# A change to a kernel

A Trainium2 kernel in Tile. Each change is traced through the code before it is run; then its result is given, and at the end why.

## The inputs

From the reference program:

~~~python
D_MODEL = 1024
BATCH = 1
SEQ = 256
DEPTH = 1
CONV_CH = D_MODEL // 2
CONV_K = 31
CONV_GROUPS = 8
POOL_CH = D_MODEL // 2
POOL_WINDOWS = (2, 4, 8, 16)
N_POOL_GROUPS = len(POOL_WINDOWS)
POOL_GROUP_CH = POOL_CH // N_POOL_GROUPS
POOL_GROUP_OUT = D_MODEL // N_POOL_GROUPS
N_BRANCH = 2
COL_A_VAL = CONV_CH
COL_A_GATE = 2 * CONV_CH
COL_POOL = 2 * CONV_CH + POOL_CH
COL_GATE_A = COL_POOL + D_MODEL
IN_COLS = COL_POOL + N_BRANCH * D_MODEL
D_FF = ((8 * D_MODEL // 3 + 127) // 128) * 128
FFN_K = 3
ALPHA = (2.0 * DEPTH) ** 0.25
BETA = (8.0 * DEPTH) ** -0.25
LN_EPS = 1e-5
N_MOD = 6
DEPTH_2 = 2
N_MIXERS = 3
GDN_DK = 128
GDN_DV = 128
GDN_HEADS = D_MODEL // GDN_DK
GDN_CONV = 4
GDN_CHUNK = 64
GDN_QK = GDN_HEADS * GDN_DK
GDN_V = GDN_HEADS * GDN_DV
GDN_IN = 2 * GDN_QK + 2 * GDN_V + 2 * GDN_HEADS
MOBA_DH = 128
MOBA_HEADS = D_MODEL // MOBA_DH
MOBA_BLOCK = 256
MOBA_TOPK = 3
MOBA_QBLOCK = 16
ROPE_THETA = 500000.0
ROPE_DIMS = MOBA_DH // 4
RET_DK = 256
def setup_inputs(seed=0):
    out = dict(first_inputs(seed))
    for name, value in second_inputs(seed + 1).items():
        if name != "x":
            out[name + "_2"] = value
    return out
def setup_inputs(seed=0):
    import zlib
    import numpy as np
    out = dict(_drawn_inputs(seed))
    spreads = {}
    factors = {'b_ada': 8.0,
     'b_dw_a': 8.0,
     'ln_a_g': 8.0,
     'ln_a_b': 49.013,
     'pool_scale': 8.0,
     'b_dw_f': 8.0,
     'a_norm_g_2': 22.712}
    for name, (base, spread) in spreads.items():
        noise = np.random.default_rng([zlib.crc32(name.encode()), seed]).standard_normal(out[name].shape)
        drawn = base * np.exp(spread * noise) if base else spread * noise
        out[name] = jnp.asarray(drawn.astype(out[name].dtype))
    for name, factor in factors.items():
        out[name] = (out[name] * factor).astype(out[name].dtype)
    return out
~~~

## The kernel

This version passes the check below. Parts that the changes do not touch are left out, as marked.

~~~python
from contextlib import ExitStack
import numpy as np
import concourse.bass as bass
import concourse.tile as tile
from concourse import mybir
from concourse._compat import with_exitstack
F32 = mybir.dt.float32
F32R = mybir.dt.float32r
AF = mybir.ActivationFunctionType
OP = mybir.AluOpType
PSUM = bass.MemoryType.PSUM
S = 256
D = 1024
KT = D // 128
CONV_K = 31
POOL_WINDOWS = (2, 4, 8, 16)
ALPHA = 2.0 ** 0.25
ALPHA2 = 4.0 ** 0.25
DFF = 2816
FT = DFF // 128
NH = 8
LN_EPS = 1e-5
NORM_EPS = 1e-6
BIG = 1e30
C_ID, C_U, C_US, C_NM, C_CS = 0, 128, 256, 384, 512
C_PW = C_CS + 512
C_W = C_PW + 3
C_BAND = C_W
C_ALL = C_BAND + 4 * 384
# ... lines 30 to 55 left out
    def __init__(self, parts, a, b, kind, axis=None, rows=128):
        self.parts, self.a, self.b, self.kind, self.rows = parts, a, b, kind, rows
        self.subs = [Sub(self, i, axis) for i in range(2 if axis else 1)]
        self.loaded = False
class Sub:
    def __init__(self, chunk, i, axis):
        self.chunk, self.i, self.axis = chunk, i, axis
        self.split = self.done = False
class Stream:
    def __init__(self, nc, ctx, tc, chunks, R, H, LA):
        self.nc, self.ch, self.R, self.H, self.LA = nc, chunks, R, H, LA
        self.raw_p = ctx.enter_context(tc.tile_pool(name="raw", bufs=R))
        self.hi_p = ctx.enter_context(tc.tile_pool(name="whi", bufs=H))
        self.lo_p = ctx.enter_context(tc.tile_pool(name="wlo", bufs=H))
        self.subs = [u for c in chunks for u in c.subs]
        self.ssub = [(i, u) for i, u in enumerate(self.subs) if u.chunk.kind == "s"]
        self.pos = self.nl = self.ns = 0
        self.hold_split = True
    def _load(self, c):
        c.raw = self.raw_p.tile([128, 2048], F32, tag="raw", name="raw")
        c.view = c.raw[:, 0:c.a * c.b].rearrange("p (a b) -> p a b", a=c.a)
        for sl, src in c.parts:
            self.nc.sync.dma_start(c.view if sl is None else c.view[:, :, sl], src)
        c.loaded = True
    def _split(self, u):
        c = u.chunk
        na, nb = c.a, c.b
        raw = c.view
# ... lines 84 to 89 left out
        hi = self.hi_p.tile([128, 1024], F32R, tag="whi", name="whi")
        lo = self.lo_p.tile([128, 1024], F32R, tag="wlo", name="wlo")
# ... lines 92 to 96 left out
    def pump(self):
        while True:
            go = False
            if self.nl < len(self.ch):
                j = self.nl - self.R
                if j < 0 or all(u.split or u.done for u in self.ch[j].subs):
                    self._load(self.ch[self.nl])
                    self.nl += 1
                    go = True
            if self.ns < len(self.ssub):
                i, u = self.ssub[self.ns]
                j = self.ns - self.H
                if u.chunk.loaded and i <= self.pos + self.LA and (j < 0 or self.ssub[j][1].done):
                    self._split(u)
                    self.ns += 1
                    go = True
            if not go:
                return
    def next(self):
        self.pump()
        u = self.subs[self.pos]
        assert u.chunk.loaded and (u.chunk.kind != "s" or u.split), (self.pos, u.chunk.kind)
        self.pos += 1
        return u
    def done(self, u):
        u.done = True
        self.pump()
class Side:
    def __init__(self):
        self.tasks = []
    def add(self, gen):
        self.tasks.append([gen, 1])
    def tick(self):
        for t in list(self.tasks):
            t[1] -= 1
            if t[1] <= 0:
                try:
                    t[1] = next(t[0]) or 1
                except StopIteration:
                    self.tasks.remove(t)
    def drain(self):
        while self.tasks:
            self.tick()
class HL:
    def __init__(self, pairs, per):
        self.pairs, self.per = pairs, per
    def _at(self, w, kt, n):
        t = self.pairs[kt // self.per][w]
        i = kt % self.per
        return t[:, i, :] if n == 1 else t[:, i:i + n, :]
    def h(self, kt, n=1):
        return self._at(0, kt, n)
    def l(self, kt, n=1):
        return self._at(1, kt, n)
@with_exitstack
def model_kernel(ctx, tc, a, R=3, H=6, LA=4):
    nc = tc.nc
    v_, s_, g_, t_ = nc.vector, nc.scalar, nc.gpsimd, nc.tensor
    ctx.enter_context(tc.manual_schedule())
    chunks = []
    def wsrc(w, r0, nk, c0, n):
        return w[r0:r0 + nk * 128, c0:c0 + n].rearrange("(k p) n -> p k n", p=128)
    def add(kind, w, r0, nk, c0, n, axis=None):
        chunks.append(Chunk([(None, wsrc(w, r0, nk, c0, n))], nk, n, kind, axis))
    def add_T(w, c0, kind="s"):
        add(kind, w, 0, KT, c0, 256, "n")
    def add_N(w, nchunk, kind="s"):
        for j in range(nchunk):
            add(kind, w, j * 256, 2, 0, D, "k")
    def add_N512(w, c0, c1):
        for kk in range(2):
            chunks.append(Chunk([(slice(0, 256), wsrc(w, kk * 512, 4, c0, 256)),
                                 (slice(256, 512), wsrc(w, kk * 512, 4, c1, 256))] if c1 != c0 + 256 else
                                [(None, wsrc(w, kk * 512, 4, c0, 512))], 4, 512, "s", "k"))
    w_ada, w_in = a["w_ada"][0], a["w_in"][0]
    def ffn_chunks(w13, w2):
        add_N512(w13, 0, DFF)
        for j in range(1, 11):
            add_T(w13, j * 256)
            add_T(w13, DFF + j * 256)
        add_N(w2, 11)
    for j in range(6, 14):
        add_T(w_in, j * 256, "f")
    for j in range(2):
        add("f", a["w_pw_a"][0], 0, 4, j * 512, 512, "n")
    chunks.append(Chunk([(None, a["w_pool"][0].rearrange("g p n -> p g n"))], 4, 256, "f", "k"))
    add_N(a["w_out"][0], 4, "f")
    ffn_chunks(a["w_up"][0], a["w_down"][0])
    aw = a["a_w_in_2"][0]
    add_N512(aw, 3 * D, 3 * D + 256)
    add("s", aw, 0, KT, 4096, 16)
    for j in range(4):
        add_T(aw, j * 256)
        add_T(aw, D + j * 256)
    for j in range(4):
        add_T(aw, 2 * D + j * 256)
    add_N512(aw, 3 * D + 512, 3 * D + 768)
    add_N(a["a_w_out_2"][0], 4)
    ffn_chunks(a["f_w13_2"][0], a["f_w2_2"][0])
    bq = a["b_w_qkv_2"][0]
    add_N512(bq, 2 * D, 2 * D + 256)
    for j in range(4):
        add_T(bq, j * 256)
        add_T(bq, D + j * 256)
    add_N512(bq, 2 * D + 512, 2 * D + 768)
    add_N(a["b_w_out_2"][0], 4)
    ffn_chunks(a["f_w13_2"][1], a["f_w2_2"][1])
    const = ctx.enter_context(tc.tile_pool(name="const", bufs=1))
    xp = ctx.enter_context(tc.tile_pool(name="xp", bufs=1))
    gbp = ctx.enter_context(tc.tile_pool(name="gbp", bufs=1))
    hhp = ctx.enter_context(tc.tile_pool(name="hhp", bufs=1))
    sm = ctx.enter_context(tc.tile_pool(name="sm", bufs=4))
    psA = ctx.enter_context(tc.tile_pool(name="psA", bufs=4, space=PSUM))
    psB = ctx.enter_context(tc.tile_pool(name="psB", bufs=4, space=PSUM))
    def bank_a(name="acc"):
        return psA.tile([128, 512], F32, tag="acc", name=name)
    def bank_b(name="pb"):
        return psB.tile([128, 512], F32, tag="pb", name=name)
    ct = const.tile([128, C_W], F32, name="ct")
    cT = const.tile([128, 8], F32, name="cT")
    x = xp.tile([128, 2, D], F32, name="x")
    ident = ct[:, C_ID:C_ID + 128]
    U = ct[:, C_U:C_U + 128]
    US = ct[:, C_US:C_US + 128]
    NM = ct[:, C_NM:C_NM + 128]
    mhalf = ct[:, C_PW:C_PW + 1]
    phalf = ct[:, C_PW + 1:C_PW + 2]
    pm16 = ct[:, C_PW + 2:C_PW + 3]
    ones = const.tile([128, 128], F32, name="ones")
    cols = const.tile([128, 3 * 128 + 96], F32, name="cols")
    modT = const.tile([128, 48], F32, name="modT")
    b_adaT = cols[:, 0:48]
    b_dwaT = cols[:, 48:52]
    lnagT = cols[:, 52:56]
    lnabT = cols[:, 56:60]
    pscT = cols[:, 60:68]
    b_dwfT = cols[:, 68:112]
    w_dwaT = cols[:, 128:252].rearrange("p (j c) -> p j c", c=4)
    aconvT = cols[:, 384:480].rearrange("p (j c) -> p j c", c=24)
    def wdwf_col(j, t):
        r = j * 44 + t
        return cols[:, 252 + r - 128:253 + r - 128] if r >= 128 else cols[:, 256 + r:257 + r]
    W = Stream(nc, ctx, tc, chunks, R, H, LA)
    side = Side()
    tick = side.tick
    GB = {}
    def load_gb(key, gsrc, bsrc):
        gt = gbp.tile([128, D], F32, tag="g", name="gt")
        bt = gbp.tile([128, D], F32, tag="b", name="bt")
        nc.sync.dma_start(gt, gsrc.partition_broadcast(128))
        nc.sync.dma_start(bt, bsrc.partition_broadcast(128))
        GB[key] = (gt, bt)
    ROW = {}
    def ada_fold(jobs):
        for k in range(KT):
            for acc, ts in jobs:
                w = ts[k // 4][:, k % 4, :]
                if k == 0:
                    v_.tensor_scalar(acc, w, cT[:, 0:1], None, op0=OP.mult)
                else:
                    v_.scalar_tensor_tensor(acc, w, cT[:, k:k + 1], acc, OP.mult, OP.add)
    def ada_cols(acc, n, t, plus):
        pb = bank_b("mod")
        for i in range(n):
            t_.matmul(pb[:, i:i + 1], acc[:, i * 128:(i + 1) * 128], ones[:, 0:1], start=True, stop=True)
        if plus:
            v_.scalar_tensor_tensor(modT[:, t:t + n], pb[:, 0:n], 1.0, b_adaT[:, t:t + n], OP.add, OP.add)
        else:
            v_.tensor_add(modT[:, t:t + n], pb[:, 0:n], b_adaT[:, t:t + n])
    def ada_row_start(m, pool):
        ROW[m] = pool.tile([128, D], F32, tag="row", name="row", bufs=1)
        nc.sync.dma_start(ROW[m], a["b_ada"][0][m * D:(m + 1) * D].partition_broadcast(128))
    def ada_row(acc, m, j):
        pb = bank_b("row")
        t_.matmul(pb[:, 0:256], ones, acc, start=True, stop=True)
        sl = slice(j * 256, (j + 1) * 256)
        v_.tensor_add(ROW[m][:, sl], pb[:, 0:256], ROW[m][:, sl])
    def rstd_of(mv):
        v_.tensor_scalar(mv[:, 2:3], mv[:, 1:2], LN_EPS, None, op0=OP.add)
        g_.tensor_tensor(mv[:, 3:4], mv[:, 2:3], mhalf, OP.pow)
        return mv[:, 0:1], mv[:, 3:4]
    def ln_stats(y):
        st = sm.tile([128, 2, 6], F32, tag="st", name="st")
        for b in range(2):
            v_.bn_stats(st[:, b, :], y[:, b * 512:(b + 1) * 512])
        mv = sm.tile([128, 4], F32, tag="mv", name="mv")
        v_.bn_aggr(mv[:, 0:2], st)
        return rstd_of(mv)
    def h_tiles():
        return HL([(hhp.tile([128, KT, 256], F32R, tag="hh", name="hh"),
                    hhp.tile([128, KT, 256], F32R, tag="hl", name="hl"))], KT)
    def hl_write(dh, dl, src):
        s_.activation(dh, src, AF.Copy)
        v_.tensor_sub(dl, src, dh.bitcast(F32))
    def to_T(src, half, out, mod=None, pool=None):
        ts = slice(half * 128, (half + 1) * 128)
        for b in range(2):
# ... lines 294 to 298 left out
            if mod is not None:
                sc, sh = mod
                full = pool.tile([128, 4, 128], F32, tag="full", name="full", bufs=1)
# ... lines 302 to 307 left out
    def mm_T(out, wh, wl, n0, X, nk):
        for k in range(nk):
            w1, w2 = wh[:, k, n0:n0 + 128], wl[:, k, n0:n0 + 128]
            t_.matmul(out, w1, X.h(k), start=(k == 0), stop=False)
            t_.matmul(out, w1, X.l(k), start=False, stop=False)
            t_.matmul(out, w2, X.h(k), start=False, stop=(k == nk - 1))
    def mm_Tf(out, w, n0, X, nk):
        for k in range(nk):
            t_.matmul(out, w[:, k, n0:n0 + 128], X[:, k, :], start=(k == 0), stop=(k == nk - 1))
    def pair_T(X, f32=False):
        pb = bank_b()
        for i in range(2):
            u = W.next()
            o = pb[:, i * 256:(i + 1) * 256]
            if f32:
                mm_Tf(o, u.chunk.view, i * 128, X, KT)
            else:
                mm_T(o, u.wh, u.wl, 0, X, KT)
            W.done(u)
            tick()
        return pb
    def mm_N(out, wh, wl, X, kt, half, first, last):
        ts = slice(half * 128, (half + 1) * 128)
        lh, ll = X.h(kt)[:, ts], X.l(kt)[:, ts]
        t_.matmul(out, lh, wh, start=first, stop=False)
        t_.matmul(out, lh, wl, start=False, stop=False)
        t_.matmul(out, ll, wh, start=False, stop=last)
    def stage_N(X, nk, tail, part1, part2, f32=False, before=None):
        acc = [[bank_a() for _ in range(2)] for _ in range(2)]
        def step(u, kt, half, b):
            sl = slice(b * 512, (b + 1) * 512)
            o = acc[half][b]
            if f32:
                t_.matmul(o, X[:, kt, half * 128:(half + 1) * 128], u.chunk.view[:, u.i, sl],
                          start=(kt == 0), stop=(kt == nk - 1))
            else:
                mm_N(o, u.wh[:, 0, sl], u.wl[:, 0, sl], X, kt, half, kt == 0, kt == nk - 1)
        for kt in range(nk - tail):
            if before and kt in before:
                before[kt]()
            u = W.next()
            for half in range(2):
                for b in range(2):
                    step(u, kt, half, b)
                if half == 0:
                    tick()
            W.done(u)
            tick()
        side.drain()
        held = [None] * tail
        for b in range(2):
            for i in range(tail):
                if b == 0:
                    held[i] = W.next()
                step(held[i], nk - tail + i, 0, b)
        part1(0, acc[0])
        for b in range(2):
            for i in range(tail):
                step(held[i], nk - tail + i, 1, b)
                if b == 1:
                    W.done(held[i])
        part2(0)
        part1(1, acc[1])
        return lambda: part2(1)
    def group_N512(X, mid, evict, mid2=None):
        us = []
        accs = [bank_a("n0"), bank_a("n1")]
        for half in range(2):
            for g in range(4):
                if half == 0:
                    us.append(W.next())
                u = us[g]
                for k in range(2):
                    kt = g * 2 + k
                    mm_N(accs[half], u.wh[:, k, :], u.wl[:, k, :], X, kt, half, kt == 0, kt == KT - 1)
                if half == 1:
                    W.done(u)
                if g == 1 or half == 1:
                    tick()
            if half == 0:
                evict(0, accs[0])
                if mid:
                    mid()
            else:
                evict(1, accs[1])
    def ln_affine(half, gb, mean, rstd):
        g, bt = GB[gb]
        xs = x[:, half, :]
        for b in range(2):
            sl = slice(b * 512, (b + 1) * 512)
            v_.scalar_tensor_tensor(xs[:, sl], xs[:, sl], mean, g[:, sl], OP.subtract, OP.mult)
        for b in range(2):
            sl = slice(b * 512, (b + 1) * 512)
            v_.scalar_tensor_tensor(xs[:, sl], xs[:, sl], rstd, bt[:, sl], OP.mult, OP.add)
    def res_part1(half, acc, gb, alpha, row=None, pool=None):
        xs = x[:, half, :]
        st = sm.tile([128, 2, 6], F32, tag="st", name="st")
        for b in range(2):
            sl = slice(b * 512, (b + 1) * 512)
            src = acc[b]
            if row is not None:
                src = pool.tile([128, 512], F32, tag="gm", name="gm", bufs=1)
                v_.tensor_mul(src, acc[b], row[:, sl])
            v_.scalar_tensor_tensor(xs[:, sl], xs[:, sl], alpha, src, OP.mult, OP.add)
            v_.bn_stats(st[:, b, :], xs[:, sl])
        mv = sm.tile([128, 4], F32, tag="mv", name="mv")
        v_.bn_aggr(mv[:, 0:2], st)
        mean, rstd = rstd_of(mv)
        ln_affine(half, gb, mean, rstd)
    with tc.tile_pool(name="blk1", bufs=1) as b1:
        with tc.tile_pool(name="pro", bufs=1) as pro:
            crow = pro.tile([8, 128], F32, name="crow")
            nc.sync.dma_start(crow, a["c"].rearrange("o (r p) -> (o r) p", p=128))
            nc.sync.dma_start(ct[:, C_ID:C_ID + 128], a["table"][:, C_ID:C_ID + 128])
            nc.sync.dma_start(ct[:, C_PW:C_W], a["table"][:, C_PW:C_W])
            for half in range(2):
                nc.sync.dma_start(x[:, half, :], a["x"][0, half * 128:(half + 1) * 128, :])
            rows = pro.tile([128, 3, 128], F32, name="rows")
            arow = pro.tile([96, 128], F32, name="arow")
            g_.memset(ones, 1.0)
            g_.memset(rows, 0.0)
            def put_rows(src, r0, n, at, col):
                nc.sync.dma_start(rows[at:at + n, col, :], src[r0:r0 + n])
            r2 = lambda ap: ap.rearrange("r (t p) -> (r t) p", p=128)
            wdwf = r2(a["w_dw_f"][0])
            badar = pro.tile([48, 128], F32, name="badar")
            nc.sync.dma_start(badar, r2(a["b_ada"]))
            adaK, winK = {}, {}
            def load_K(kt):
                t = W.raw_p.tile([128, 8, 256], F32, tag="raw", name="adak")
                for i, m in enumerate((1, 0)):
                    nc.sync.dma_start(t[:, :, i * 128:(i + 1) * 128], wsrc(w_ada, 0, KT, m * D + kt * 128, 128))
                w1 = W.hi_p.tile([128, 1024], F32, tag="whi", name="wk1")
                nc.sync.dma_start(w1, w_in[kt * 128:(kt + 1) * 128, 0:1024])
                w2 = W.lo_p.tile([128, 512], F32, tag="wlo", name="wk2")
                nc.sync.dma_start(w2, w_in[kt * 128:(kt + 1) * 128, 1024:1536])
                adaK[kt], winK[kt] = t, (w1, w2)
# ... lines 445 to 451 left out
            xnT = hhp.tile([128, KT, 256], F32, tag="hl", name="xnT")
            hF = hhp.tile([128, KT, 256], F32, tag="hh", name="hF")
            for half in range(2):
                mean, rstd = ln_stats(x[:, half, :])
                y = b1.tile([128, D], F32, tag="y", name="y", bufs=1)
# ... lines 457 to 466 left out
            def mod_a(kt):
                acc = b1.tile([128, 256], F32, tag="ada", name="acc", bufs=3)
                for k in range(KT):
                    for i in range(2):
                        o, w = acc[:, i * 128:(i + 1) * 128], adaK[kt][:, k, i * 128:(i + 1) * 128]
                        if k == 0:
                            v_.tensor_scalar(o, w, cT[:, 0:1], None, op0=OP.mult)
                        else:
                            v_.scalar_tensor_tensor(o, w, cT[:, k:k + 1], o, OP.mult, OP.add)
                return acc
            def mod_b(kt, acc):
                pb = bank_b("mod")
                for i in range(2):
                    t_.matmul(pb[:, i:i + 1], acc[:, i * 128:(i + 1) * 128], ones[:, 0:1], start=True, stop=True)
                v_.scalar_tensor_tensor(modT[:, 8 + kt:9 + kt], pb[:, 0:1], 1.0, b_adaT[:, 8 + kt:9 + kt], OP.add, OP.add)
                v_.tensor_add(modT[:, kt:kt + 1], pb[:, 1:2], b_adaT[:, kt:kt + 1])
                v_.tensor_scalar(hF[:, kt, :], xnT[:, kt, :], modT[:, 8 + kt:9 + kt], modT[:, kt:kt + 1], OP.mult, OP.add)
            mod_b(0, mod_a(0))
            for kt in range(KT):
# ... lines 486 to 493 left out
                for n, nt in enumerate(order):
                    if n == 4 and acc is not None:
                        mod_b(kt + 1, acc)
                    t_.matmul(kb[n // 2][:, (n % 2) * 256:(n % 2 + 1) * 256], w1[:, nt * 128:(nt + 1) * 128], hF[:, kt, :],
                              start=(kt == 0 and n % 2 == 0), stop=(kt == KT - 1), skip_group_check=True)
                if kt == 4:
# ... lines 500 to 509 left out
                    band = pro.tile([128, 4, 384], F32, name="band")
                    nc.sync.dma_start(band, a["table"][:, C_BAND:C_ALL].rearrange("p (g t) -> p g t", g=4))
            def p2(pb):
                return pb.rearrange("p (i t) -> p i t", i=2)
            va = pro.tile([128, 4, 30 + S], F32, tag="t1", name="va")
            uN = pro.tile([128, 2, 512], F32, tag="t2", name="uN")
            g_.memset(va[:, :, 0:30], 0.0)
            pr = bank_b()
            for i in range(3):
# ... lines 519 to 521 left out
            sg = pro.tile([128, 4, 256], F32, tag="cv", name="sg")
# ... lines 523 to 527 left out
            cv = pro.tile([128, 4, 256], F32, tag="cv2", name="cv")
            pf = pro.tile([128, 4, 256], F32, tag="t3", name="pf")
            sga = pro.tile([128, 8, 256], F32, name="sga")
            sgb = pro.tile([128, 8, 256], F32, name="sgb")
            sq = pro.tile([128, 4, 256], F32, name="sq")
            wm = pro.tile([128, 128], F32, name="wm")
            g_.memset(wm, 1.0 / 512)
            st = {}
            def pool_gen():
                for g in range(4):
                    if g % 2 == 0:
                        yield 1
                        pb = bank_b("band")
                    o = (g % 2) * 256
                    us = slice(g * 128, (g + 1) * 128)
                    t_.matmul(pb[:, o:o + 256], uN[:, 0, us], band[:, g, 0:256], start=True, stop=False)
                    t_.matmul(pb[:, o + 128:o + 256], uN[:, 1, us], band[:, g, 256:384], start=False, stop=True)
                    if g % 2 == 1:
                        s_.activation(pf[:, g - 1:g + 1, :], p2(pb), AF.Copy)
            def conv_gen():
# ... lines 548 to 568 left out
                rs = pro.tile([128, 256], F32, name="rs")
                v_.tensor_scalar(rs, pv[:, 0:256], LN_EPS, None, op0=OP.add)
                s_.activation(rs, rs, AF.Sqrt)
                rr = pro.tile([128, 256], F32, name="rr")
# ... lines 573 to 579 left out
            def ada_load(m, j):
                ts = []
                for i, (p, tag) in enumerate(((W.hi_p, "whi"), (W.lo_p, "wlo"))):
                    t = p.tile([128, 4, 256], F32, tag=tag, name="adat")
                    g_.dma_start(t, wsrc(w_ada, i * 512, 4, m * D + j * 256, 256))
                    ts.append(t)
                adat[m, j] = ts
            jobs = [(2, j) for j in range(4)] + [(4, j) for j in range(4)] + [(3, j) for j in range(4)]
            def ada_gen():
                for n in range(0, len(jobs), 2):
                    js = [(b1.tile([128, 256], F32, tag="ada", name="acc", bufs=3), adat.pop(jobs[n + i])) for i in range(2)]
# ... lines 591 to 610 left out
            mg = [pro.tile([128, 4, 256], F32, tag="t1", name="mg0"), pro.tile([128, 4, 256], F32, tag="cv", name="mg1")]
            for q in range(4):
# ... lines 613 to 616 left out
                W.done(u)
                tick()
                d = sga[:, 2 * q:2 * q + 2, :]
                v_.tensor_mul(d, d, p2(pb))
            for half in range(2):
# ... lines 622 to 634 left out
                W.done(u)
                tick()
            class MG:
                def __getitem__(self, i):
                    p, k, ts = i
                    return mg[k // 4][p, k % 4, ts]
            X = h_tiles()
            def up1(half, acc):
                res_part1(half, acc, "ln1", ALPHA, row=ROW[2], pool=b1)
                xs = x[:, half, :]
                mean, rstd = ln_stats(xs)
                y = b1.tile([128, D], F32, tag="y", name="y", bufs=1)
                v_.tensor_scalar(y, xs, mean, rstd, OP.subtract, OP.mult)
                st[half] = y
            mid = stage_N(MG(), 8, 4, up1, lambda half: to_T(st[half], half, X, (32, 24), b1), f32=True)
        def conv_ff(out, pb, t0):
            ps = [pb[:, i * 256:(i + 1) * 256] for i in range(2)]
            for i in range(2):
                s_.activation(out[:, i, :], ps[i], AF.Identity, scale=wdwf_col(2, t0 + i), bias=b_dwfT[:, t0 + i:t0 + i + 1])
            for sh in (1, 2):
                for i in range(2):
                    v_.scalar_tensor_tensor(out[:, i, sh:256], ps[i][:, 0:256 - sh], wdwf_col(2 - sh, t0 + i),
                                            out[:, i, sh:256], OP.mult, OP.add)
        with tc.tile_pool(name="ff", bufs=2) as ff, tc.tile_pool(name="fh", bufs=1) as fp:
            f = HL([(fp.tile([128, FT, 256], F32R, name="fh"), fp.tile([128, FT, 256], F32R, name="fl"))], FT)
            def gate_up(j, o0, o1):
                s_.activation(o1, o1, AF.Gelu_apprx_tanh)
                v_.tensor_mul(o0, o0, o1)
                hl_write(f.h(2 * j, 2), f.l(2 * j, 2), o0)
            def otile(part):
                return ff.tile([128, 2, 256], F32, tag=f"o{part}", name="o")
            nt = [None, None]
            def ev_up(half, acc):
                nt[half] = ff.tile([128, 512], F32, tag="nt", name="nt")
                s_.activation(nt[half], acc, AF.Copy)
# ... lines 670 to 683 left out
            def row_gen():
                ada_row_start(5, b1)
                ld = {}
                def load(i):
                    t = b1.tile([128, 4, 256], F32, tag="adx", name="adx", bufs=2)
                    g_.dma_start(t, wsrc(w_ada, (i % 2) * 512, 4, 5 * D + (i // 2) * 256, 256))
                    ld[i] = t
                load(0)
                load(1)
                yield 6
                for i in range(8):
                    if i % 2 == 0:
                        acc = b1.tile([128, 256], F32, tag="ada", name="acc", bufs=3)
# ... lines 697 to 724 left out
            X = h_tiles()
            mid = stage_N(f, FT, 4, lambda half, acc: res_part1(half, acc, "ln2", ALPHA, row=ROW[5], pool=b1),
                          lambda half: to_T(x[:, half, :], half, X))
    def ffn(X, mid, gb, last, gkey, gsrc):
        with tc.tile_pool(name="ff2", bufs=2) as ff, tc.tile_pool(name="fh2", bufs=1) as fp:
            f = HL([(fp.tile([128, FT, 256], F32R, name="fh"), fp.tile([128, FT, 256], F32R, name="fl"))], FT)
            nt = [None, None]
            def ev(half, acc):
                t = ff.tile([128, 256], F32, tag="nt", name="nt")
                s_.activation(t, acc[:, 0:256], AF.Silu)
                v_.tensor_mul(t, t, acc[:, 256:512])
                nt[half] = t
            def first():
                bk = bank_a("ut")
                for half in range(2):
                    for i in range(2):
                        c0 = i * 256 + half * 128
                        t_.transpose(bk[:, c0:c0 + 128], nt[half][:, i * 128:(i + 1) * 128], ident)
                    if half == 0:
                        yield 2
                hl_write(f.h(0, 2), f.l(0, 2), bk.rearrange("p (i t) -> p i t", i=2))
# ... lines 746 to 748 left out
            for j in range(1, 11):
                pb = pair_T(X)
                sg = ff.tile([128, 512], F32, tag="sg", name="sg")
# ... lines 752 to 756 left out
            def p1(half, acc):
                res_part1(half, acc, gb, ALPHA2)
                if last:
                    nc.sync.dma_start(a["out"][0, half * 128:(half + 1) * 128, :], x[:, half, :])
            mid = stage_N(f, FT, 4, p1, (lambda half: None) if last else (lambda half: to_T(x[:, half, :], half, out)))
        return out, mid
    def hv(pb):
        return pb.rearrange("p (h t) -> p h t", h=4)
    with tc.tile_pool(name="gd", bufs=1) as gd:
        dtb = gd.tile([128, 8], F32, name="dtb")
        nc.sync.dma_start(dtb, a["a_dt_bias_2"][0].partition_broadcast(128))
        nal = gd.tile([128, 8], F32, name="nal")
        nc.sync.dma_start(nal, a["a_a_log_2"][0].partition_broadcast(128))
        ngb = gd.tile([128, 128], F32, name="ngb")
        nc.sync.dma_start(ngb, a["a_norm_g_2"][0].partition_broadcast(128))
        zg = gd.tile([128, 2, 8, 128], F32, name="zg")
        def z_group(j, mid):
            def evict(half, p):
                z4 = zg[:, half, j * 4:j * 4 + 4, :]
                s_.activation(z4, hv(p), AF.Silu)
                g_.tensor_tensor(z4, z4, ngb[:, None, :].to_broadcast([128, 4, 128]), OP.mult)
            group_N512(X, mid, evict)
        z_group(0, mid)
        load_gb("l1a", a["ln1_g_2"][0], a["ln1_b_2"][0])
        def small(name):
            return gd.tile([128, 2, 8], F32, name=name)
# ... lines 783 to 785 left out
        gc = gd.tile([128, 24], F32, name="gc")
        ssb = gd.tile([128, 4, 8], F32, name="ssb")
        L0 = gd.tile([128, 8, 2, 256], F32, name="L0")
        L1 = gd.tile([128, 8, 2, 128], F32, name="L1")
        st = {}
        u = W.next()
        pba = bank_b("ba")
# ... lines 793 to 798 left out
        baT = gd.tile([16, 256], F32, name="baT")
        s_.activation(baT, pba[0:16, 0:256], AF.Copy)
        s_.activation(nal, nal, AF.Exp)
        def gates_gen():
# ... lines 803 to 805 left out
            ba = gd.tile([128, 2, 16], F32, name="ba")
# ... lines 807 to 830 left out
            for q in range(2):
                for half in range(2):
# ... lines 833 to 847 left out
                    s_.activation(d, d, AF.Exp)
                st["E", q] = True
        side.add(gates_gen())
        def conv4(tile0, out):
            pb = pair_T(X)
            ps = [pb[:, i * 256:(i + 1) * 256] for i in range(2)]
            for i in range(2):
                s_.activation(out[:, i, :], ps[i], AF.Copy, scale=aconvT[:, 3, tile0 + i:tile0 + i + 1])
            for sh in (1, 2, 3):
                for i in range(2):
                    t = tile0 + i
                    v_.scalar_tensor_tensor(out[:, i, sh:256], ps[i][:, 0:256 - sh], aconvT[:, 3 - sh, t:t + 1],
                                            out[:, i, sh:256], OP.mult, OP.add)
            s_.activation(out, out, AF.Silu)
        def pair_gen(j, qk):
            sqt = gd.tile([128, 2, 2, 256], F32, tag="sqt", name="sqt", bufs=1)
            for m in range(2):
                s_.activation(sqt[:, m], qk[:, m], AF.Square)
            while not st.get(("E", j // 2)):
                yield 1
            yield 2
            pss = bank_a("pss")
            for m in range(2):
                for half in range(2):
                    for i in range(2):
                        cc = m * 4 + half * 2 + i
                        t_.matmul(pss[:, cc:cc + 1], sqt[:, m, i, half * 128:(half + 1) * 128], ones[:, 0:1],
                                  start=True, stop=True)
            hs = slice(2 * j, 2 * j + 2)
            v_.tensor_scalar(ssb[:, j, :], pss[:, 0:8], NORM_EPS, None, op0=OP.add)
            s4 = ssb[:, j, :].rearrange("p (a h i) -> p a h i", a=2, h=2)
            rc = sm.tile([128, 2, 2], F32, tag="rc", name="rc")
            v_.reciprocal(rc, s4[:, 1])
            g_.tensor_tensor(rk[:, :, hs], s4[:, 1], phalf[:, None, :].to_broadcast([128, 2, 2]), OP.pow)
            v_.tensor_scalar(rq[:, :, hs], s4[:, 0], 128.0 * NORM_EPS, None, op0=OP.mult)
            v_.tensor_mul(rho[:, :, hs], rc, beta[:, :, hs])
            qT, kT = qk[:, 0], qk[:, 1]
            for i in range(2):
                h = 2 * j + i
                pb = bank_a("kk")
                p0 = pb.rearrange("p (a t) -> p a t", a=2)
                t_.matmul(p0[:, 0, :], kT[:, i, 0:128], kT[:, i, :], start=True, stop=True)
                t_.matmul(p0[:, 1, :], kT[:, i, 0:128], qT[:, i, :], start=True, stop=True)
                pb = bank_a("kk")
                p1 = pb[:, 0:256].rearrange("p (a t) -> p a t", a=2)
                t_.matmul(p1[:, 0, :], kT[:, i, 128:256], kT[:, i, 128:256], start=True, stop=True)
                t_.matmul(p1[:, 1, :], kT[:, i, 128:256], qT[:, i, 128:256], start=True, stop=True)
                for m in range(2):
                    v_.scalar_tensor_tensor(L0[:, h, m, :], p0[:, m, :], rho[:, 0, h:h + 1], L0[:, h, 1, :],
                                            OP.mult, OP.mult)
                    v_.scalar_tensor_tensor(L1[:, h, m, :], p1[:, m, :], rho[:, 1, h:h + 1], L1[:, h, 1, :],
                                            OP.mult, OP.mult)
                yield 1
            st["L", j] = True
        RW = 1056
        rr = [gd.tile([128, RW], F32, tag=f"rr{i}", name="rr") for i in range(3)]
        tmp = gd.tile([128, 128], F32, tag="junk", name="tmp", bufs=2)
        wv = gd.tile([128, 2, 8, 128], F32, name="wv")
        oh = gd.tile([128, KT, 256], F32R, name="oh")
        Tm = [gd.tile([128, 8, 128], F32, tag=f"tm{ck}", name="Tm") for ck in range(2)]
        Tt = [gd.tile([128, 8, 128], F32, tag=f"tt{ck}", name="Tt") for ck in range(2)]
        LM = [None] * 2
        Xs = [None] * 2
        for t in (*Tm, *Tt, *rr):
            g_.memset(t, 0.0)
        g_.memset(rr[2][:, 0:1024:33], 1.0)
        GB4 = [slice(32 * b, 32 * b + 32) for b in range(4)]
        def LT(ck, h):
            return L0[:, h, 0, 0:128] if ck == 0 else L1[:, h, 0, :]
        def LTs(ck):
            return L0[:, :, 0, 0:128] if ck == 0 else L1[:, :, 0, :]
        def base_gen():
            G, R, RT = rr
            def blk(t):
                return t[:, 0:1024].rearrange("p (i j) -> p i j", i=32)
            def sub(t):
                return t.rearrange("p (s r) -> p s r", s=2)[:, :, 0:512].rearrange("p s (i j) -> p s i j", i=16)
            def combo(t, p):
                return blk(t)[p].rearrange("p i c -> p c i")
            while not all(st.get(("L", j)) for j in range(4)):
                yield 1
            for p in GB4:
                for ck in range(2):
                    s_.activation(combo(G, p)[:, ck * 8:ck * 8 + 8, :], LTs(ck)[p, :, p], AF.Copy)
            lm = gd.tile([128, 8, 128], F32, tag="sqt", name="lm0")
            LM[0] = [lm[:, 0:4], lm[:, 4:8]]
            LM[1] = [gd.tile([128, 4, 128], F32, tag="og", name="lm1", bufs=2) for _ in range(2)]
            for t in (lm, *LM[1]):
                g_.memset(t, 0.0)
            v_.transpose(out=blk(R), in_=blk(G))
            RL, TL = sub(R), sub(RT)
            yield 1
            for j in range(15):
                n, w = 15 - j, j + 1
                li = RL[:, :, j + 1:16, j:j + 1].to_broadcast([128, 2, n, w])
                tj = TL[:, :, j:j + 1, 0:w].to_broadcast([128, 2, n, w])
                tv = tmp[:, 0:2 * n * w].rearrange("p (s n w) -> p s n w", s=2, w=w)
                v_.tensor_mul(tv, li, tj)
                v_.tensor_sub(TL[:, :, j + 1:16, 0:w], TL[:, :, j + 1:16, 0:w], tv)
                if j % 3 == 2:
                    yield 1
            s_.activation(blk(R), blk(RT).rearrange("p i j -> p j i"), AF.Copy)
            v_.transpose(out=blk(G), in_=blk(RT))
            v_.transpose(out=blk(RT), in_=blk(R))
            for b, p in enumerate(GB4):
                c0 = 32 * b
                for ck in range(2):
                    cc = slice(ck * 8, ck * 8 + 8)
                    for q in range(2):
                        s_.activation(LM[ck][q][p, :, c0 + 16:c0 + 32], LTs(ck)[p, 4 * q:4 * q + 4, c0 + 16:c0 + 32],
                                      AF.Copy, scale=pm16[p])
                    v_.tensor_copy(Tt[ck][p, :, p], combo(G, p)[:, cc, :])
                    s_.activation(Tm[ck][p, :, p], combo(RT, p)[:, cc, :], AF.Copy)
            st["T"] = True
        H4 = range(4)
        cs = [slice(i * 128, (i + 1) * 128) for i in H4]
        GR = [(ck, q) for q in range(2) for ck in range(2)]
        def mm4(lhs, rhs, pb=None):
            pb = bank_b("m4") if pb is None else pb
            for i in H4:
                t_.matmul(pb[:, cs[i]], lhs(i), rhs(i), start=True, stop=True)
            return pb
        def neg(dst, src):
            v_.tensor_scalar(dst, src, -1.0, None, op0=OP.mult)
        po = {}
        wt = {}
        og = {}
        oT = []
        def rms(q, half):
            p = po[q, half]
            for i in H4:
                junk = gd.tile([128, 128], F32, tag="junk", name="junk", bufs=2)
                s_.activation(junk, p[:, cs[i]], AF.Square, accum_out=mss[:, half, q * 4 + i:q * 4 + i + 1])
            m = mss[:, half, q * 4:q * 4 + 4]
            v_.scalar_tensor_tensor(m, m, 1.0 / 128, rq[:, half, q * 4:q * 4 + 4], OP.mult, OP.add)
            g_.tensor_tensor(m, m, mhalf.to_broadcast([128, 4]), OP.pow)
        def scale_o(q, half):
            o = gd.tile([128, 4, 128], F32, tag="og", name="og", bufs=2)
            for i in H4:
                h = q * 4 + i
                v_.scalar_tensor_tensor(o[:, i, :], po[q, half][:, cs[i]], mss[:, half, h:h + 1], zg[:, half, h, :],
                                        OP.mult, OP.mult)
            og[q, half] = o
        def put_o(q, half):
            pb = bank_b("ot")
            for i in H4:
                t_.transpose(pb[:, cs[i]], og[q, half][:, i, :], ident)
            ts = slice(half * 128, (half + 1) * 128)
            hl_write(oT[0].h(q * 4, 4)[:, :, ts], oT[0].l(q * 4, 4)[:, :, ts], hv(pb))
        def tail_gen():
            while not st.get("T"):
                yield 1
            yield 1
            X1 = [gd.tile([128, 8, 128], F32, tag=f"rr{ck}", name="X1") for ck in range(2)]
            for ck in range(2):
                Xs[ck] = gd.tile([128, 8, 128], F32, tag="qk", name="Xs", bufs=2)
                g_.memset(Xs[ck], 0.0)
            for ck, q in GR:
                hs = slice(q * 4, q * 4 + 4)
                pb = mm4(lambda i: LM[ck][q][:, i, :], lambda i: Tm[ck][:, q * 4 + i, :])
                v_.scalar_tensor_tensor(X1[ck][:, hs, :], hv(pb), -1.0, ident[:, None, :].to_broadcast([128, 4, 128]),
                                        OP.mult, OP.add)
                if ck:
                    yield 1
            for ck, q in GR:
                hs = slice(q * 4, q * 4 + 4)
                pb = mm4(lambda i: Tt[ck][:, q * 4 + i, :], lambda i: X1[ck][:, q * 4 + i, :])
                s_.activation(Tm[ck][:, hs, :], hv(pb), AF.Copy)
                pb = mm4(lambda i: X1[ck][:, q * 4 + i, :], lambda i: Tt[ck][:, q * 4 + i, :])
                s_.activation(Tt[ck][:, hs, :], hv(pb), AF.Copy)
                if ck:
                    yield 1
            for ck, q in GR:
                hs = slice(q * 4, q * 4 + 4)
                pb = mm4(lambda i: LT(ck, q * 4 + i), lambda i: Tm[ck][:, q * 4 + i, :])
                for o in (0, 64):
                    s_.activation(Xs[ck][o + 32:o + 64, hs, o:o + 32], hv(pb)[o + 32:o + 64, :, o:o + 32], AF.Copy)
                if ck:
                    yield 1
            for ck, q in GR:
                hs = slice(q * 4, q * 4 + 4)
                pb = mm4(lambda i: Tt[ck][:, q * 4 + i, :], lambda i: Xs[ck][:, q * 4 + i, :])
                for o in (0, 64):
                    neg(Tm[ck][o + 32:o + 64, hs, o:o + 32], hv(pb)[o + 32:o + 64, :, o:o + 32])
                pb = mm4(lambda i: Xs[ck][:, q * 4 + i, :], lambda i: Tt[ck][:, q * 4 + i, :])
                for o in (0, 64):
                    neg(Tt[ck][o:o + 32, hs, o + 32:o + 64], hv(pb)[o:o + 32, :, o + 32:o + 64])
                if ck:
                    yield 1
            for ck, q in GR:
                hs = slice(q * 4, q * 4 + 4)
                pb = bank_b("m4")
                for i in H4:
                    t_.matmul(pb[:, i * 128:i * 128 + 64], LT(ck, q * 4 + i)[0:64, :], Tm[ck][0:64, q * 4 + i, 0:64],
                              start=True, stop=True)
                s_.activation(Xs[ck][64:128, hs, 0:64], hv(pb)[64:128, :, 0:64], AF.Copy)
                if ck:
                    yield 1
            for ck, q in GR:
                hs = slice(q * 4, q * 4 + 4)
                pb = bank_b("m4")
                for i in H4:
                    t_.matmul(pb[0:64, i * 128:i * 128 + 64], Xs[ck][64:128, q * 4 + i, 0:64],
                              Tt[ck][64:128, q * 4 + i, 64:128], start=True, stop=True)
                neg(Tt[ck][0:64, hs, 64:128], hv(pb)[0:64, :, 0:64])
                if ck:
                    yield 1
            oT.append(HL([(oh[:, 4 * i:4 * i + 4], gd.tile([128, 4, 256], F32R, tag=f"rr{i}", name="ol")) for i in range(2)], 4))
            wt[0] = gd.tile([128, 8, 128], F32, tag="tm0", name="w0")
            wt[1] = gd.tile([128, 8, 128], F32, tag="tm1", name="w1")
            for q in range(2):
                hs = slice(q * 4, q * 4 + 4)
                pb = mm4(lambda i: Tt[0][:, q * 4 + i, :], lambda i: wv[:, 0, q * 4 + i, :])
                s_.activation(wt[0][:, hs, :], hv(pb), AF.Copy)
            yield 1
            for q in range(2):
                hs = slice(q * 4, q * 4 + 4)
                pb = mm4(lambda i: L0[:, q * 4 + i, 0, 128:256], lambda i: wt[0][:, q * 4 + i, :])
                v_.tensor_sub(wv[:, 1, hs, :], wv[:, 1, hs, :], hv(pb))
                po[q, 0] = mm4(lambda i: L0[:, q * 4 + i, 1, 0:128], lambda i: wt[0][:, q * 4 + i, :], bank_a("o0"))
                rms(q, 0)
            yield 1
            for q in range(2):
                hs = slice(q * 4, q * 4 + 4)
                pb = mm4(lambda i: Tt[1][:, q * 4 + i, :], lambda i: wv[:, 1, q * 4 + i, :])
                s_.activation(wt[1][:, hs, :], hv(pb), AF.Copy)
                scale_o(q, 0)
            yield 1
            for q in range(2):
                pb = bank_a("o1")
                for i in H4:
                    h = q * 4 + i
                    t_.matmul(pb[:, cs[i]], L0[:, h, 1, 128:256], wt[0][:, h, :], start=True, stop=False)
                    t_.matmul(pb[:, cs[i]], L1[:, h, 1, :], wt[1][:, h, :], start=False, stop=True)
                po[q, 1] = pb
                rms(q, 1)
                put_o(q, 0)
            yield 1
            for q in range(2):
                scale_o(q, 1)
            yield 1
            for q in range(2):
                put_o(q, 1)
                st["o", q] = True
        for j in range(4):
            qk = gd.tile([128, 2, 2, 256], F32, tag="qk", name="qk", bufs=2)
            conv4(2 * j, qk[:, 0])
            conv4(8 + 2 * j, qk[:, 1])
            side.add(pair_gen(j, qk))
        side.add(base_gen())
        side.add(tail_gen())
        def v_gen(j, vT):
            yield 2
            pb = bank_a("vtp")
            for i in range(2):
                for half in range(2):
                    cc = (i * 2 + half) * 128
                    t_.transpose(pb[:, cc:cc + 128], vT[:, i, half * 128:(half + 1) * 128], ident)
            for i in range(2):
                for half in range(2):
                    h = 2 * j + i
                    cc = (i * 2 + half) * 128
                    s_.activation(wv[:, half, h, :], pb[:, cc:cc + 128], AF.Copy, scale=rk[:, half, h:h + 1])
        for j in range(4):
            vT = gd.tile([128, 2, 256], F32, tag="qk", name="vT", bufs=2)
            conv4(16 + 2 * j, vT)
            side.add(v_gen(j, vT))
        z_group(1, None)
        X = h_tiles()
        def need(q):
            while not st.get(("o", q)):
                tick()
        need(0)
        mid = stage_N(oT[0], 8, 4, lambda half, acc: res_part1(half, acc, "l1a", ALPHA2),
                      lambda half: to_T(x[:, half, :], half, X), before={4: lambda: need(1)})
    X, mid = ffn(X, mid, "l2a", False, None, (a["ln2_g_2"][0], a["ln2_b_2"][0]))
    with tc.tile_pool(name="mo", bufs=1) as mo:
        vN = mo.tile([128, 2, 8, 128], F32, name="vN")
        def v_group(j, mid):
            group_N512(X, mid, lambda half, p: s_.activation(vN[:, half, j * 4:j * 4 + 4, :], hv(p), AF.Copy))
        v_group(0, mid)
        load_gb("l1b", a["ln1_g_2"][1], a["ln1_b_2"][1])
        oT = HL([(mo.tile([128, KT, 256], F32R, name="oh"), mo.tile([128, KT, 256], F32R, name="ol"))], KT)
        msk = mo.tile([128, 3, 128], F32, name="msk")
        g_.memset(msk[:, 1, :], 0.0)
        pm = bank_b()
        t_.transpose(pm[:, 0:128], NM, ident)
        v_.tensor_copy(msk[:, 0, :], pm[:, 0:128])
        v_.tensor_copy(msk[:, 2, :], pm[:, 0:128])
        swap = [(i + 16) % 32 for i in range(32)]
        scale = 128.0 ** -0.5
        cs_b = ct[0:32, None, C_CS:C_CS + 256].to_broadcast([32, 2, 256])
        sn_b = ct[0:32, None, C_CS + 256:C_CS + 512].to_broadcast([32, 2, 256])
        st = {"v": 1}
        def rope(out):
            pb = pair_T(X)
            p3 = pb.rearrange("p (i t) -> p i t", i=2)
            s_.activation(out, p3, AF.Copy)
            t1 = mo.tile([32, 2, 256], F32, tag="t1", name="t1", bufs=2)
            v_.stream_shuffle(t1.rearrange("p i t -> p (i t)"), out[0:32].rearrange("p i t -> p (i t)"), swap)
            v_.tensor_mul(t1, t1, sn_b)
            v_.tensor_mul(out[0:32], p3[0:32], cs_b)
            v_.tensor_add(out[0:32], out[0:32], t1)
        def head_gen(h, qT, kT):
            yield 1
            pb = bank_b("sc")
            t_.matmul(pb[:, 0:128], qT[:, 0:128], kT[:, 0:128], start=True, stop=True)
            t_.matmul(pb[:, 128:384], qT[:, 128:256], kT, start=True, stop=True)
            p3 = pb[:, 0:384].rearrange("p (b t) -> p b t", b=3)
            sc = mo.tile([128, 3, 128], F32, tag="sc", name="sc", bufs=4)
            v_.tensor_add(sc, p3, msk)
            mx = sm.tile([128, 8], F32, tag="mx", name="mx")
            v_.tensor_reduce(mx[:, 0:3], sc, mybir.AxisListType.X, OP.max)
            v_.tensor_tensor(mx[:, 1:2], mx[:, 1:2], mx[:, 2:3], OP.max)
            v_.tensor_scalar(mx[:, 4:6], mx[:, 0:2], -scale, None, op0=OP.mult)
            s_.activation(sc[:, 0, :], sc[:, 0, :], AF.Exp, scale=scale, bias=mx[:, 4:5], accum_out=mx[:, 6:7])
            s_.activation(sc[:, 1:3, :], sc[:, 1:3, :], AF.Exp, scale=scale, bias=mx[:, 5:6], accum_out=mx[:, 7:8])
            rc = sm.tile([128, 2], F32, tag="rc2", name="rc2")
            v_.reciprocal(rc, mx[:, 6:8])
            v_.tensor_scalar(sc[:, 0, :], sc[:, 0, :], rc[:, 0:1], None, op0=OP.mult)
            v_.tensor_scalar(sc[:, 1:3, :], sc[:, 1:3, :], rc[:, 1:2], None, op0=OP.mult)
# ... lines 1169 to 1172 left out
            pT = mo.tile([128, 384], F32, tag="pT", name="pT", bufs=4)
            s_.activation(pT, pt[:, 0:384], AF.Copy)
            yield 1
            while st["v"] <= h // 4:
                yield 1
            po = bank_b("po")
            t_.matmul(po[:, 0:256], vN[:, 0, h, :], pT[:, 0:256], start=True, stop=False)
            t_.matmul(po[:, 128:256], vN[:, 1, h, :], pT[:, 256:384], start=False, stop=True)
            hl_write(oT.h(h), oT.l(h), po[:, 0:256])
            st["o", h] = True
        for j in range(4):
            qT = mo.tile([128, 2, 256], F32, tag="qT", name="qT", bufs=2)
            kT = mo.tile([128, 2, 256], F32, tag="kT", name="kT", bufs=2)
# ... lines 1186 to 1189 left out
        v_group(1, None)
        st["v"] = 2
        X = h_tiles()
        def need_h(h):
            while not st.get(("o", h)):
                tick()
        mid = stage_N(oT, 8, 4, lambda half, acc: res_part1(half, acc, "l1b", ALPHA2),
                      lambda half: to_T(x[:, half, :], half, X), before={k: (lambda k=k: need_h(k)) for k in range(4)})
    ffn(X, mid, "l2b", True, None, (a["ln2_g_2"][1], a["ln2_b_2"][1]))
_INS = ['x', 'c', 'w_ada', 'b_ada', 'w_in', 'w_dw_a', 'b_dw_a', 'ln_a_g', 'ln_a_b', 'w_pw_a',
# ... lines 1200 to 1202 left out
_OUT = ((1, 256, 1024), 'float32')
def kernel(**inputs):
# ... lines 1205 to 1209 left out
    for name in _INS:
        arr = np.ascontiguousarray(inputs[name])
        arrays[f"in_{name}_dram"] = arr
        aps[name] = nc.dram_tensor(f"in_{name}_dram", arr.shape, mybir.dt.from_np(arr.dtype), kind="ExternalInput").ap()
    arrays["in_table_dram"] = const_table()
    aps["table"] = nc.dram_tensor("in_table_dram", (128, C_ALL), F32, kind="ExternalInput").ap()
    aps["out"] = nc.dram_tensor("out_0_dram", _OUT[0], F32, kind="ExternalOutput").ap()
# ... lines 1217 to 1221 left out
~~~

## The check

Each version is built for the chip and then run in the instruction-level simulator with its race detector on. The run must end, and the outputs must be finite and agree with the reference within bounds. A version can fail by a data race, a semaphore race, a deadlock, NaN or inf, wrong values, a read of memory that it has not written, or a refusal by the build. The simulator fills memory that was never written with NaN and refuses most reads of bytes that still belong to an earlier tile. Tile gives a tile its slot at its first write; tiles of one tag take their slots in the order in which the code first writes them, while other ready work may be reordered; a deadlock over slots is found when the kernel is built.

## Change 1, to the kernel above

~~~diff
--- before.py
+++ after.py
@@ -188,9 +188,9 @@
     for j in range(4):
         add_T(aw, j * 256)
         add_T(aw, D + j * 256)
+    add_N512(aw, 3 * D + 512, 3 * D + 768)
     for j in range(4):
         add_T(aw, 2 * D + j * 256)
-    add_N512(aw, 3 * D + 512, 3 * D + 768)
     add_N(a["a_w_out_2"][0], 4)
     ffn_chunks(a["f_w13_2"][0], a["f_w2_2"][0])
     bq = a["b_w_qkv_2"][0]
@@ -382,8 +382,7 @@
                     mm_N(accs[half], u.wh[:, k, :], u.wl[:, k, :], X, kt, half, kt == 0, kt == KT - 1)
                 if half == 1:
                     W.done(u)
-                if g == 1 or half == 1:
-                    tick()
+                tick()
             if half == 0:
                 evict(0, accs[0])
                 if mid:
@@ -999,9 +998,6 @@
                 yield 1
             yield 1
             X1 = [gd.tile([128, 8, 128], F32, tag=f"rr{ck}", name="X1") for ck in range(2)]
-            for ck in range(2):
-                Xs[ck] = gd.tile([128, 8, 128], F32, tag="qk", name="Xs", bufs=2)
-                g_.memset(Xs[ck], 0.0)
             for ck, q in GR:
                 hs = slice(q * 4, q * 4 + 4)
                 pb = mm4(lambda i: LM[ck][q][:, i, :], lambda i: Tm[ck][:, q * 4 + i, :])
@@ -1009,6 +1005,9 @@
                                         OP.mult, OP.add)
                 if ck:
                     yield 1
+            for ck in range(2):
+                Xs[ck] = gd.tile([128, 8, 128], F32, tag=("rr2", "sqt")[ck], name="Xs")
+                g_.memset(Xs[ck], 0.0)
             for ck, q in GR:
                 hs = slice(q * 4, q * 4 + 4)
                 pb = mm4(lambda i: Tt[ck][:, q * 4 + i, :], lambda i: X1[ck][:, q * 4 + i, :])
@@ -1053,6 +1052,8 @@
                 if ck:
                     yield 1
             oT.append(HL([(oh[:, 4 * i:4 * i + 4], gd.tile([128, 4, 256], F32R, tag=f"rr{i}", name="ol")) for i in range(2)], 4))
+            while not all(st.get(("v", j)) for j in range(4)):
+                yield 1
             wt[0] = gd.tile([128, 8, 128], F32, tag="tm0", name="w0")
             wt[1] = gd.tile([128, 8, 128], F32, tag="tm1", name="w1")
             for q in range(2):
@@ -1096,8 +1097,9 @@
             side.add(pair_gen(j, qk))
         side.add(base_gen())
         side.add(tail_gen())
+        z_group(1, None)
         def v_gen(j, vT):
-            yield 2
+            yield 3
             pb = bank_a("vtp")
             for i in range(2):
                 for half in range(2):
@@ -1108,11 +1110,11 @@
                     h = 2 * j + i
                     cc = (i * 2 + half) * 128
                     s_.activation(wv[:, half, h, :], pb[:, cc:cc + 128], AF.Copy, scale=rk[:, half, h:h + 1])
+            st["v", j] = True
         for j in range(4):
             vT = gd.tile([128, 2, 256], F32, tag="qk", name="vT", bufs=2)
             conv4(16 + 2 * j, vT)
             side.add(v_gen(j, vT))
-        z_group(1, None)
         X = h_tiles()
         def need(q):
             while not st.get(("o", q)):
~~~

### Trace

1. The diff, in order:
 - The chunk list puts the second z pair (2 raw chunks, 4 subs) ahead of the four v chunks.
 - `group_N512` ticks after every g, 8 ticks instead of 5.
 - `Xs` leaves tag "qk" and its memset moves after the first GR loop, using tags "rr2" and "sqt".
 - `tail_gen` waits for four ("v", j) flags before `wt`.
 - `z_group(1, None)` moves before the v loop.
 - `v_gen` yields 3 instead of 2 and sets its flag.

2. Does the weight order match its consumers? After the four q/k rounds, the code takes 4 subs in `z_group(1)`, then 2 per `conv4(16 + 2j)`. The list gives z as kind "s", axis "k" (4 subs), then four `add_T` (2 subs each). Shapes agree: `u.wh[:, k, :]` with 512 columns. All 4 z subs stay held through half 0. With H=6, sub n needs only sub n-6 done, and those precede z. No stall.

3. Number ticks from the start of `z_group(1)`. It gives 1-8, then the v convs give 9-10, 11-12, 13-14 and 15-16. `pair_gen(3)` squares at 1. If its E flag is set, it resumes at 3 (pss, `rk`, head 6), runs head 7 at 4 and sets L at 5. The gate yields are partly left out, but old code had only two ticks before vT0's write, and now there are ten. `rk` is therefore written earlier relative to `v_gen`.

4. Could yield 3 break the two-slot "qk" ring? `v_gen(0)` is added after tick 10. It starts at 11 with count 3, counts down at 12 and 13, and transposes at 14. `conv4(20)` issues tick 14 inside `pair_T`, before `s_.activation(out[:, i, :] ...)` first writes vT2. The margin is exact but the release comes first. `v_gen(1)` starts at 13 and reads at 16, again before vT3's first write. vT0 and vT1 need qk2 and qk3, whose readers ended by 5. No `Xs` sits in this ring now.

5. `base_gen` starts at 5, runs its j groups at 6-10 and sets T at 11. `tail_gen` passes at 11, then runs loop 1 at 12-13, `Xs` and loop 2 at 14-15, and later loops through 23. The flag wait comes at 24. `v_gen(2)` runs at 18. `v_gen(3)`, added after 16, starts at 17 and runs at 20. All flags exist by 24, and `need(0)` keeps ticking, so the loop ends. All of `wv` is written before the first `Tt[0]` product reads it.

6. Are the new `Xs` homes free? "rr2" holds RT, last read by the `Tm` copy from `combo(RT, p)` before `st["T"] = True`. Its 1056 floats hold 1024. "sqt" holds lm0, read as `LM[0][q]` in both q halves of loop 1. Xs[1] is first written by the memset after that loop. "ol" takes only rr0 and rr1, so rr2 is not shared again. The memset covers both tiles before the partial copies and the full reads by matmul, so no unwritten byte is read. Both tags already have one slot, so no space is added.

7. Tail products now overlap `pair_T`. Can PSUM slots lock? conv4(20)'s pb is held over ticks 13 and 14, while loop 1 writes two m4 banks and loop 2 four. Each is evacuated in its own step, leaving three reusable banks. Strict rotation would reach pb, so rotation matters. The prologue bears on this: eight 256-column groups and two 512-column groups fill six banks and psA has four. At least two psB banks are held for all kt while `mod_b` takes seven more from psB. Slots therefore come from those free, and pb is not waited for.

8. psA: n0 is held over ticks 1-4 with pss and four kk tiles, each consumed in its step. The slot argument is the same. The Trainium skill's PSUM page says that different engines must not touch one bank and quadrant together; pb, n0 and m4 occupy distinct banks. o0 and o1 are finished before `stage_N` takes its four.

9. Extra ticks elsewhere: `z_group(0)` and `v_group(0)` follow a drain, so no side task exists. In `v_group(1)` heads 4-7 still stop at `while st["v"] <= h // 4`, holding four pT in four buffers. Part of `head_gen` is left out, but its flag gate is printed.

10. X: the old hh/hl are read by `conv4(22)` before `to_T` writes the new pair. `zg` for q=1 is written before `scale_o`.

11. No fault was found. The riskiest access is vT2's first write over vT0. Tick 14 inside `pair_T` places the transposes ahead of it. The next risk is pb held against six m4 tiles, closed by step 7. The forecast is a pass.

Verdict before the run: it passes the check (chance of passing: 88 in 100).

### Result

The version passed the check.

## Why change 1 passed

A near version deadlocked:

~~~text
DeadlockException: Deadlock detected!
Tile raw_4675 (needed by I-4676, InstDMACopy from kernel.py::78) is waiting for a slot of tag 'raw' (without tag= or offset=, a tile's tag is its name) of pool 'raw' (bufs=3); all of that tag's slots are held by raw_4367, raw_4448, raw_4566.
Tile vT_4536 (needed by I-4636, InstActivation from kernel.py::854) is waiting for a slot of tag 'qk' of pool 'gd' (bufs=2); all of that tag's slots are held by vT_4337, vT_4418.
Tile m4_4690 (needed by I-4691, InstMatmult from kernel.py::967) is waiting for a slot of tag 'pb' of pool 'psB' (bufs=4); all of that tag's slots are held by m4_4678, m4_4684, pb_4537, pb_4646.
[cut]
~~~

From that version to this one:

~~~diff
--- before.py
+++ after.py
@@ -1100,5 +1100,5 @@
         z_group(1, None)
         def v_gen(j, vT):
-            yield 4
+            yield 3
             pb = bank_a("vtp")
             for i in range(2):
~~~

The tight place is the two-slot "qk" ring. vT0 and vT1 fill it, so vT2's first write, the scaled copy in `conv4(20)`, needs vT0's transposes. Counting ticks from the start of `z_group(1, None)`, `v_gen(0)` starts at 11. `yield 3` resumes it at 14, the second tick inside that `pair_T`, so the transposes are queued before the copy.

With `yield 4` they come at tick 15, after the copy. The message shows this: vT_4536, needed by I-4636 InstActivation, waits while vT_4337 and vT_4418 hold "qk". At tick 15 `tail_gen` runs ahead of `v_gen(0)` in the side list. Its m4_4678 and m4_4684 are evacuated by ScalarE copies queued behind I-4636, likely the second half of loop 2. With pb_4537 and pb_4646 they fill psB, so I-4691 InstMatmult for m4_4690 cannot start. The transposes of vT0 sit behind it on TensorE, which closes the cycle. The waiting raw DMA is likely a consequence.

The deciding rule comes from the message and code: a slot's release must not be queued behind work that waits for that slot. The Trainium skill's PSUM page gives the strict FIFO of ScalarE, and matmuls in program order. At tick 14, loop 2's four m4 evacuations also precede vT2's copy.

On a chip. No chip run of this version is shown, and a pass in the simulator leaves that open.

The trace in hindsight. The forecast was right. Step 4 decided it: tick 14 against vT2's first write, "The margin is exact but the release comes first", and the near version confirms that one tick more fails. Step 7 rested partly on left-out lines, since the allocation of `kb` is not printed; its fear of a psB lock is what the near version met, but there the two m4 tiles were stuck behind vT2's copy. Step 3 assumed the E flag, whose gate yields are partly left out. The pass settles the ("v", j) wait, the new `Xs` homes and the weight order for the simulator.

To carry over. When a generator's delay or its place among ticks changes, count the tick that queues the last read of a ring tile and check that it precedes the first write of the tile that reuses the slot, including what the same engine queues between them.
